# A change to a kernel

A Trainium2 kernel in Tile. Each change is traced through the code before it is run; then its result is given, and at the end why.

## The inputs

From the reference program:

~~~python
D_MODEL = 1024
BATCH = 1
SEQ = 256
DEPTH = 2
N_MIXERS = 2
N_RET_LAYERS = (DEPTH + 1) // 2
N_MLA_LAYERS = DEPTH // 2
MIX_WIDTH = D_MODEL
MEM_LEN = 256
MEM_HEADS = 4
MEM_HEAD_DIM = 64
MEM_WIDTH = MEM_HEADS * MEM_HEAD_DIM
TOK_WIDTH = MIX_WIDTH - MEM_WIDTH
RET_HEADS = 6
RET_DK = 128
RET_DV = TOK_WIDTH // RET_HEADS
RET_CHUNK = 128
RET_IN = 4 * TOK_WIDTH + MEM_WIDTH
MLA_HEADS = 6
MLA_NOPE = 64
MLA_ROPE = 32
MLA_DV = TOK_WIDTH // MLA_HEADS
MLA_Q_RANK = 256
MLA_KV_RANK = 128
MLA_IN = MLA_Q_RANK + MLA_KV_RANK + MLA_ROPE + MEM_WIDTH
MLA_SCALE = (MLA_NOPE + MLA_ROPE) ** -0.5
Q_BLOCK = 128
D_FF = 2816
FFN_RES_WEIGHT = 0.5
ROPE_THETA = 10000.0
NORM_EPS = 1e-6
kernel_name = "hybrid_retention_mla_memory_macaron_encoder"
_drawn_inputs = setup_inputs
def setup_inputs(seed: int = 0) -> dict:
    key = jax.random.key(seed)
    ks = jax.random.split(key, 17)
    f32 = jnp.float32
    def w(k, shape, fan_in):
        return jax.random.normal(k, shape, f32) * (fan_in ** -0.5)
    def gain(k, shape):
        return 1.0 + 0.02 * jax.random.normal(k, shape, f32)
    x = jax.random.normal(ks[0], (BATCH, SEQ, D_MODEL), f32)
    mem = jax.random.normal(ks[1], (BATCH, MEM_LEN, D_MODEL), f32)
    offsets = jax.random.randint(ks[2], (BATCH, 1), 0, 1024, dtype=jnp.int32)
    positions = (offsets + jnp.arange(SEQ, dtype=jnp.int32)[None, :]).astype(jnp.int32)
    base_decay = jnp.log(1.0 - 2.0 ** (-5.0 - jnp.arange(RET_HEADS, dtype=f32)))
    ret_log_decay = base_decay[None, None, :] * (1.0 + 0.05 * jax.random.normal(ks[10], (N_RET_LAYERS, 2, RET_HEADS), f32))
    return {
        "x": x,
        "mem": mem,
        "positions": positions,
        "norm_gains": gain(ks[3], (DEPTH, 6, D_MODEL)),
        "ffn_w_gu": w(ks[4], (DEPTH, 2, D_MODEL, 2 * D_FF), D_MODEL),
        "ffn_w_down": w(ks[5], (DEPTH, 2, D_FF, D_MODEL), D_FF),
        "w_o": w(ks[6], (DEPTH, MIX_WIDTH, D_MODEL), MIX_WIDTH),
        "mem_norm": gain(ks[7], (D_MODEL,)),
        "mem_w_kv": w(ks[8], (DEPTH, D_MODEL, 2 * MEM_WIDTH), D_MODEL),
        "ret_w_in": w(ks[9], (N_RET_LAYERS, D_MODEL, RET_IN), D_MODEL),
        "ret_log_decay": ret_log_decay,
        "ret_head_norm": gain(ks[11], (N_RET_LAYERS, RET_HEADS, RET_DV)),
        "mla_w_in": w(ks[12], (N_MLA_LAYERS, D_MODEL, MLA_IN), D_MODEL),
        "mla_q_norm": gain(ks[13], (N_MLA_LAYERS, MLA_Q_RANK)),
        "mla_kv_norm": gain(ks[14], (N_MLA_LAYERS, MLA_KV_RANK)),
        "mla_w_uq": w(ks[15], (N_MLA_LAYERS, MLA_Q_RANK, MLA_HEADS * (MLA_NOPE + MLA_ROPE)), MLA_Q_RANK),
        "mla_w_ukv": w(ks[16], (N_MLA_LAYERS, MLA_KV_RANK, MLA_HEADS * (MLA_NOPE + MLA_DV)), MLA_KV_RANK),
    }
def setup_inputs(seed=0):
    import zlib
    import numpy as np
    out = dict(_drawn_inputs(seed))
    spreads = {}
    factors = {'mem_norm': 7.669, 'ret_head_norm': 9.759, 'mla_q_norm': 5.77, 'mla_kv_norm': 3.926}
    for name, (base, spread) in spreads.items():
        noise = np.random.default_rng([zlib.crc32(name.encode()), seed]).standard_normal(out[name].shape)
        drawn = base * np.exp(spread * noise) if base else spread * noise
        out[name] = __import__('jax').numpy.asarray(drawn.astype(out[name].dtype))
    for name, factor in factors.items():
        out[name] = (out[name] * factor).astype(out[name].dtype)
    return out
~~~

## The kernel

This version passes the check below. Parts that the changes do not touch are left out, as marked.

~~~python
import math
from contextlib import ExitStack
import concourse.bass as bass
import concourse.tile as tile
from concourse import mybir
from concourse.masks import make_identity
from concourse._compat import with_exitstack
F32 = mybir.dt.float32
BF16 = mybir.dt.bfloat16
F32R = mybir.dt.float32r
I32 = mybir.dt.int32
AF = mybir.ActivationFunctionType
ALU = mybir.AluOpType
AX = mybir.AxisListType
P = 128
DM = 1024
KB = DM // P
FF = 2816
FC = 256
NFC = FF // FC
EPS = 1e-6
RH = 6
MH = 4
TWO_PI = 2.0 * math.pi
@with_exitstack
def kernel_body(ctx, tc, x, mem, positions, norm_gains, ffn_w_gu, ffn_w_down, w_o,
# ... lines 27 to 29 left out
    V, S, G, T = nc.vector, nc.scalar, nc.gpsimd, nc.tensor
    const = ctx.enter_context(tc.tile_pool(name="const", bufs=1))
    wp = ctx.enter_context(tc.tile_pool(name="wp", bufs=9))
    zp = ctx.enter_context(tc.tile_pool(name="zp", bufs=4))
    wk = ctx.enter_context(tc.tile_pool(name="wk", bufs=2))
    sm = ctx.enter_context(tc.tile_pool(name="sm", bufs=3))
    ps = ctx.enter_context(tc.tile_pool(name="ps", bufs=8, space=bass.MemoryType.PSUM))
    ctx.enter_context(tc.manual_schedule(engines={mybir.EngineType.PE}))
    def t2(name, n=512, dt=F32):
        return wk.tile([P, n], dt, name=name, tag="t2", bufs=7)
    def k1(name, n=256, dt=F32):
        return wk.tile([P, n], dt, name=name, tag="k1", bufs=13)
    def esm(name):
        return wk.tile([P, 512], F32, name=name, tag="e", bufs=5)
    def bank():
        return ps.tile([P, 512], F32, name="bank", tag="bank")
    def raw_tile():
        return wp.tile([P, 1024], F32, name="raw", tag="raw", bufs=5)
    def bcast(dst, src):
        nc.sync.dma_start(out=dst, in_=src.partition_broadcast(P))
    def gain_tile(src, tag):
        g = wk.tile([P, DM], F32, name=tag, tag=tag, bufs=1)
        bcast(g, src)
        return g
    def split(src, hi, lo):
        S.copy(out=hi, in_=src)
        V.tensor_tensor(out=lo, in0=src, in1=hi.bitcast(F32), op=ALU.subtract)
    def weights(src, cols):
        raw = raw_tile()
        dst = raw[:, :cols]
        if len(src.shape) == 3:
            dst = dst.rearrange("p (k n) -> p k n", k=src.shape[1])
        if len(src.shape) == 4:
            dst = dst.rearrange("p (k h n) -> p k h n", k=src.shape[1], h=src.shape[2])
            for k in range(src.shape[1]):
                nc.sync.dma_start(out=dst[:, k], in_=src[:, k])
        else:
            nc.sync.dma_start(out=dst, in_=src)
        wh = wp.tile([P, 1024], F32R, name="wh", tag="wh")
        wl = wp.tile([P, 1024], F32R, name="wl", tag="wl")
        split(raw[:, :cols], wh[:, :cols], wl[:, :cols])
        return wh, wl
    def mm3(dst, ah, al, bh, bl, start, stop):
        T.matmul(out=dst, lhsT=ah, rhs=bh, start=start, stop=False)
        T.matmul(out=dst, lhsT=ah, rhs=bl, start=False, stop=False)
        T.matmul(out=dst, lhsT=al, rhs=bh, start=False, stop=stop)
    def rsqrt(dst, src):
        G.tensor_tensor(out=dst, in0=src, in1=nhalf.broadcast_to(list(src.shape)), op=ALU.pow)
    def rstd_of(halves, scale, eps, tag):
        ss = sm.tile([P, 2], F32, name="ss", tag="ss")
        for i, h in enumerate(halves):
            junk = wk.tile([P, 512], BF16, name="junk", tag="junk", bufs=1)
            S.activation(out=junk[:, :h.shape[1]], in_=h, func=AF.Square, scale=scale,
                         accum_out=ss[:, i:i + 1])
        ms = sm.tile([P, 1], F32, name="ms", tag="ms")
        if len(halves) == 2:
            V.scalar_tensor_tensor(out=ms, in0=ss[:, 0:1], scalar=eps, in1=ss[:, 1:2],
                                   op0=ALU.add, op1=ALU.add)
        else:
            V.tensor_scalar(out=ms, in0=ss[:, 0:1], scalar1=eps, scalar2=None, op0=ALU.add)
        r = sm.tile([P, 1], F32, name=tag, tag=tag)
        rsqrt(r, ms)
        return r
    def transposes(srcs):
        tp = bank()
        for j, s in enumerate(srcs):
            T.transpose(out=tp[:s.shape[1], j * P:(j + 1) * P], in_=s, identity=ident)
        return tp
    def transposed(srcs, dsth, dstl):
        v = transposes(srcs)[:, :len(srcs) * P]
        split(v, dsth, dstl)
    def ztile():
        zh = zp.tile([P, KB * P], F32R, name="zh", tag="zh")
        zl = zp.tile([P, KB * P], F32R, name="zl", tag="zl")
        return zh, zl
    class Z:
        pass
    def halves(a):
        return [a[:, 0:512], a[:, 512:1024]]
    def pre(t, gain):
        z = Z()
        parts = []
        for i in range(2):
            p = t2("z")
            V.tensor_tensor(out=p, in0=halves(xt[t])[i], in1=halves(gain)[i], op=ALU.mult)
            parts.append(p)
        def put():
            z.h, z.l = ztile()
            for i in range(2):
                transposed([parts[i][:, j * P:(j + 1) * P] for j in range(4)], halves(z.h)[i], halves(z.l)[i])
            z.r = rstd_of(halves(xt[t]), 1.0 / 32.0, EPS, "rstd")
        z.put = put
        return z
    def post(t, accs, gain, half, next_gain):
        ys = []
        for i in range(2):
            y = t2("y")
            V.tensor_tensor(out=y, in0=accs[i], in1=halves(gain)[i], op=ALU.mult)
            ys.append(y)
        r = rstd_of(accs, 1.0 / 16.0 if half else 1.0 / 32.0, (4.0 if half else 1.0) * EPS, "prs")
        for i in range(2):
            xx = halves(xt[t])[i]
            V.scalar_tensor_tensor(out=xx, in0=ys[i], scalar=r, in1=xx, op0=ALU.mult, op1=ALU.add)
            if next_gain is None:
                nc.sync.dma_start(out=out[0, t * P:(t + 1) * P, i * 512:(i + 1) * 512], in_=xx)
        return None if next_gain is None else pre(t, next_gain)
    def ffn(l, j, zs, gains, extra=(), first=False):
        wgu, wd = ffn_w_gu[l, j], ffn_w_down[l, j]
        gu_w, d_w, act, at = {}, {}, {}, {}
        accs = [[None, None], [None, None]]
        extra = dict(extra)
        def load_gu(c):
            gu_w[c] = [weights(wgu[2 * u * P:(2 * u + 2) * P, :]
                               .rearrange("(k p) (h f) -> p k h f", p=P, h=2)[:, :, :, c * FC:(c + 1) * FC],
                               1024) for u in range(KB // 2)]
        def load_d(c):
            d_w[c] = [weights(wd[c * FC + b * P:c * FC + (b + 1) * P, :], 1024) for b in range(2)]
        def gu(t, c, part=None):
            z = zs[t]
            if c not in gu_w:
                load_gu(c)
            if part != 1:
                act[t, c] = bank()
            p = act[t, c]
            for k in range(KB) if part is None else range(part * 4, part * 4 + 4):
                wh, wl = gu_w[c][k // 2]
                n = slice((k % 2) * 512, (k % 2 + 1) * 512)
                m = slice(k * P, (k + 1) * P)
                mm3(p, z.h[:, m], z.l[:, m], wh[:, n], wl[:, n], k == 0, k == KB - 1)
            if part == 0:
                return
            s = k1("s")
            S.activation(out=s, in_=p[:, 0:FC], func=AF.Silu, scale=z.r)
            a = k1("a")
            V.scalar_tensor_tensor(out=a, in0=p[:, FC:2 * FC], scalar=z.r, in1=s,
                                   op0=ALU.mult, op1=ALU.mult)
            act[t, c] = a
        def tr(t, c):
            a = act.pop((t, c))
            ah, al = k1("ah", FC, F32R), k1("al", FC, F32R)
            transposed([a[:, 0:P], a[:, P:2 * P]], ah, al)
            at[t, c] = ah, al
        def down(t, c, hs=(0, 1)):
            if c not in d_w:
                load_d(c)
            ah, al = at[t, c]
            for i in hs:
                if c == 0:
                    accs[t][i] = bank()
                for b in range(2):
                    wh, wl = d_w[c][b]
                    n = slice(i * 512, (i + 1) * 512)
                    m = slice(b * P, (b + 1) * P)
                    mm3(accs[t][i], ah[:, m], al[:, m], wh[:, n], wl[:, n],
                        c == 0 and b == 0, c == NFC - 1 and b == 1)
        C = NFC - 1
        if first:
            gu(0, 0)
            zs[1].put()
            gu(1, 0, 0)
            tr(0, 0)
            gu(1, 0, 1)
            c0 = 1
            down(0, 0)
            tr(1, 0)
        else:
            gu(0, 0)
            gu(0, 1, 0)
# ... lines 198 to 233 left out
        gu(1, C, 1)
        z0 = post(0, accs[0], gain_post, True, next_gain)
        down(1, C - 1, (0,))
        tr(1, C)
        down(1, C - 1, (1,))
        down(1, C, (0,))
        if z0:
            z0.put()
        down(1, C, (1,))
        z1 = post(1, accs[1], gain_post, True, next_gain)
        return [z0, z1]
    class OutProj:
        def __init__(self, l, cs, order):
            self.l, self.cs, self.order, self.w = l, cs, order, {}
            self.accs = [None, None]
            self.done = [0, 0]
        def __call__(self, t, n=1, last=False, mid=None):
            blks = self.order[self.done[t]:self.done[t] + n]
            for k in blks:
# ... lines 253 to 267 left out
    class Mem:
        def __init__(self, l):
            self.l = l
        def load(self, mt):
            if mt == 0:
                self.gain = raw_tile()
# ... lines 274 to 284 left out
            self.parts = parts
        def put(self, mt):
            for i in range(2):
                tp = transposes([self.parts[i][:, j * P:(j + 1) * P] for j in range(4)])
                sub = lambda a: a.rearrange("p (j m) -> p j m", j=4)[:, :, mt * P:(mt + 1) * P]
                split(tp.rearrange("p (j m) -> p j m", j=4), sub(self.T[i][0]), sub(self.T[i][1]))
        def keys(self):
            self.w = [weights(mem_w_kv[self.l, 2 * u * P:(2 * u + 2) * P, :]
                              .rearrange("(k p) n -> p k n", p=P), 1024) for u in range(4)]
            self.mkT = wk.tile([P, 2, 256], F32, name="mkT", tag="mkT", bufs=1)
            p = bank()
            for b in range(2):
                for k in range(KB):
                    wh, wl = self.w[k // 2]
                    n = slice((k % 2) * 512 + b * P, (k % 2) * 512 + (b + 1) * P)
                    m = slice((k % 4) * 256, (k % 4 + 1) * 256)
                    th, tl = self.T[k // 4]
                    mm3(p[:, b * 256:(b + 1) * 256], wh[:, n], wl[:, n], th[:, m], tl[:, m],
                        k == 0, k == KB - 1)
            S.copy(out=self.mkT.rearrange("p b m -> p (b m)"), in_=p)
        def values(self):
            self.mv = wk.tile([P, 2, 256], F32, name="mv", tag="mvv", bufs=1)
            p = bank()
            for mt in range(2):
                for k in range(KB):
                    wh, wl = self.w[k // 2]
                    n = slice((k % 2) * 512 + 256, (k % 2) * 512 + 512)
                    m = slice((k % 4) * 256 + mt * P, (k % 4) * 256 + (mt + 1) * P)
                    th, tl = self.T[k // 4]
                    mm3(p[:, mt * 256:(mt + 1) * 256], th[:, m], tl[:, m], wh[:, n], wl[:, n],
                        k == 0, k == KB - 1)
            S.copy(out=self.mv.rearrange("p b m -> p (b m)"), in_=p)
    def put_T(o, cs, blk):
        for t in range(2):
            m = slice(blk * P, (blk + 1) * P)
            split(o[:, t * P:(t + 1) * P], cs[t][0][:, m], cs[t][1][:, m])
    class Head:
        def __init__(self, scale, q, k, v, rows, done):
            self.scale, self.q, self.k, self.v, self.rows, self.done = scale, q, k, v, rows, done
        def scores(self):
            sc = bank()
            for t in range(2):
                T.matmul(out=sc[:, t * 256:(t + 1) * 256], lhsT=self.q(t), rhs=self.k(), start=True, stop=True)
            v = sc.rearrange("p (n m) -> p n m", n=2)
            nb = sm.tile([P, 2], F32, name="nb", tag="nb")
            V.tensor_reduce(out=nb, in_=v, axis=AX.X, op=ALU.max)
            V.tensor_scalar(out=nb, in0=nb, scalar1=-self.scale, scalar2=None, op0=ALU.mult)
            e = self.e = esm("e")
            su = sm.tile([P, 2], F32, name="su", tag="su")
            for i in range(2):
                S.activation(out=e[:, i * 256:(i + 1) * 256], in_=v[:, i, :], func=AF.Exp, scale=self.scale,
                             bias=nb[:, i:i + 1], accum_out=su[:, i:i + 1])
            rs = sm.tile([P, 2], F32, name="rs", tag="rs")
            V.reciprocal(out=rs, in_=su)
            for i in range(2):
                V.tensor_scalar(out=e[:, i * 256:(i + 1) * 256], in0=e[:, i * 256:(i + 1) * 256],
                                scalar1=rs[:, i:i + 1], scalar2=None, op0=ALU.mult)
        def trans(self):
            tp = transposes([self.e[:, (t * 2 + m) * P:(t * 2 + m + 1) * P] for m in range(2) for t in range(2)])
            self.pT = esm("pT")
            S.copy(out=self.pT, in_=tp)
        def values(self):
            o, rows = self.done[0](), self.rows
            for m in range(2):
                T.matmul(out=o[rows, 0:256], lhsT=self.v(m), rhs=self.pT[:, m * 256:(m + 1) * 256],
                         start=m == 0, stop=m == 1)
            self.done[1](o)
    def mem_heads(mem_kv, qmT, cs):
        res = []
        for pr in range(2):
            hold = []
            def get(hold=hold):
                if not hold:
                    hold.append(bank())
                return hold[0]
            for hh in range(2):
                rows = slice(hh * 64, (hh + 1) * 64)
                res.append(Head(
                    64 ** -0.5,
                    lambda t, rows=rows, pr=pr: qmT[rows, pr, t * P:(t + 1) * P],
                    lambda rows=rows, pr=pr: mem_kv.mkT[rows, pr, :],
                    lambda m, c=(2 * pr + hh) * 64: mem_kv.mv[:, m, c:c + 64],
                    rows,
                    (get, (lambda o, pr=pr: put_T(o, cs, 6 + pr)) if hh else (lambda o: None))))
        return res
    def qm_tile():
        return wk.tile([P, 2, 256], F32, name="qmT", tag="qmT", bufs=1)
    def qm_put(qm, t, qmT):
        tp = transposes([qm[:, 0:P], qm[:, P:2 * P]])
        S.copy(out=qmT[:, :, t * P:(t + 1) * P], in_=tp[:, 0:256].rearrange("p (b q) -> p b q", b=2))
    def project(z, units, width, c0=0):
        p = bank()
        for k in range(KB):
            wh, wl, off = units[k]
            m = slice(k * P, (k + 1) * P)
            n = slice(off + c0, off + c0 + width)
            mm3(p[:, :width], z.h[:, m], z.l[:, m], wh[:, n], wl[:, n], k == 0, k == KB - 1)
        return p
    NI = 64 + 16
    def rope_angles():
        posi = sm.tile([P, 2], I32, name="posi", tag="posi", bufs=1)
        nc.sync.dma_start(out=posi, in_=positions.rearrange("o (t p) -> p (o t)", p=P))
        posf = sm.tile([P, 2], F32, name="posf", tag="posf", bufs=1)
        V.tensor_copy(out=posf, in_=posi)
# ... lines 389 to 412 left out
    def rope_tables(rr):
        v = rr.rearrange("p (w t n) -> p w t n", w=2, t=2)
        for t in range(2):
            for tabs, n0, n in ((rtab, 0, 64), (mtab, 64, 16)):
                tab = const.tile([P, 2, 2 * n], F32, name=f"tab{n}_{t}")
                S.activation(out=tab[:, :, n:2 * n], in_=v[:, :, t, n0:n0 + n], func=AF.Sin)
                V.tensor_copy(out=tab[:, 0, 0:n], in_=tab[:, 0, n:2 * n])
                V.tensor_scalar(out=tab[:, 1, 0:n], in0=tab[:, 1, n:2 * n], scalar1=-1.0, scalar2=None, op0=ALU.mult)
                tabs.append(tab)
    def rope(src, dst, heads, half, tab, tmp):
        c = tab[:, 0, :].unsqueeze(1).broadcast_to([P, heads, 2 * half])
        s0 = tab[:, 1, 0:half].unsqueeze(1).broadcast_to([P, heads, half])
        s1 = tab[:, 1, half:2 * half].unsqueeze(1).broadcast_to([P, heads, half])
        V.tensor_tensor(out=tmp[:, :, 0:half], in0=src[:, :, half:2 * half], in1=s0, op=ALU.mult)
        V.tensor_tensor(out=tmp[:, :, half:2 * half], in0=src[:, :, 0:half], in1=s1, op=ALU.mult)
        V.tensor_tensor(out=dst, in0=src, in1=c, op=ALU.mult)
        V.tensor_tensor(out=dst, in0=dst, in1=tmp, op=ALU.add)
    def heads_view(a, h):
        return a.rearrange("p (h d) -> p h d", h=h)
    def retention(zs, mkv, gains):
        w = ret_w_in[0]
        units = {}
        def load(key):
            if key in units:
                return units[key]
            kind, g = key
            res = []
            for u in range(4):
                rows = w[2 * u * P:(2 * u + 2) * P, :]
                if kind == "qm":
                    wh, wl = weights(rows[:, 3072:3328].rearrange("(k p) n -> p k n", p=P), 512)
                    width = 256
                else:
                    base = 0 if kind == "qk" else 1536
                    wh, wl = weights(rows[:, base:base + 1536].rearrange("(k p) (h f) -> p k h f", p=P, h=2)
                                     [:, :, :, g * 256:(g + 1) * 256], 1024)
                    width = 512
                res += [(wh, wl, 0), (wh, wl, width)]
            units[key] = res
            return res
        vs, gs, qkT, qr_, pTs, ypair, yns = {}, {}, {}, {}, {}, {}, {}
        cs = [None, None]
        def qk(g, t):
            p = project(zs[t], load(("qk", g)), 512)
            q = t2("qk")
            S.activation(out=q, in_=p, func=AF.Copy, scale=zs[t].r)
            qr, tmp = t2("qr"), t2("tmp")
            rope(heads_view(q, 4), heads_view(qr, 4), 4, 64, rtab[t], heads_view(tmp, 4))
            qr_[g, t] = qr
        def qk_put(g, t):
            if t == 0:
                qkT[g] = wk.tile([P, 4, 256], F32, name="qkT", tag="A", bufs=2)
            tp = transposes([qr_[g, t][:, j * P:(j + 1) * P] for j in range(4)])
            S.copy(out=qkT[g][:, :, t * P:(t + 1) * P], in_=heads_view(tp, 4))
        def vg(g, t):
# ... lines 468 to 472 left out
            rh = sm.tile([P, 1], F32, name="rh", tag="rh")
# ... lines 474 to 482 left out
        def distances():
            di = t2("di", 3 * P, I32)
            G.iota(out=di, pattern=[[1, 3 * P]], base=-P, channel_multiplier=-1)
            d = raw_tile()
            V.tensor_copy(out=d[:, 0:3 * P], in_=di)
            V.tensor_scalar(out=d[:, 384:512], in0=d[:, P:2 * P], scalar1=0.0, scalar2=None, op0=ALU.max)
            V.tensor_scalar(out=d[:, 512:640], in0=d[:, P:2 * P], scalar1=-1.0, scalar2=0.0, op0=ALU.mult, op1=ALU.max)
            dist.append(d)
        def decay(h):
            d = dist[0]
            dec = wk.tile([P, 3 * P], F32, name="dec", tag="dec", bufs=2)
            arg = dec[:, P:2 * P]
            V.tensor_scalar(out=arg, in0=d[:, 512:640], scalar1=lgb[:, RH + h:RH + h + 1], scalar2=None, op0=ALU.mult)
            V.scalar_tensor_tensor(out=arg, in0=d[:, 384:512], scalar=lgb[:, h:h + 1], in1=arg,
                                   op0=ALU.mult, op1=ALU.add)
            S.activation(out=dec[:, 0:P], in_=d[:, 0:P], func=AF.Exp, scale=nlgb[:, h:h + 1])
            S.activation(out=dec[:, 2 * P:3 * P], in_=d[:, 2 * P:3 * P], func=AF.Exp, scale=lgb[:, h:h + 1])
            S.activation(out=arg, in_=arg, func=AF.Exp)
            return dec
        def scores(g):
            for hh in range(2):
                dec = decay(2 * g + hh)
                sc = bank()
                for s in range(2):
                    T.matmul(out=sc[:, s * 256:(s + 1) * 256], lhsT=qkT[g][:, 2 + hh, s * P:(s + 1) * P],
                             rhs=qkT[g][:, hh, :], start=True, stop=True)
                pT = esm("pTr")
                for s in range(2):
                    V.scalar_tensor_tensor(out=pT[:, s * 256:(s + 1) * 256], in0=sc[:, s * 256:(s + 1) * 256],
                                           scalar=P ** -0.5, in1=dec[:, P - s * P:3 * P - s * P],
                                           op0=ALU.mult, op1=ALU.mult)
                pTs[g, hh] = pT
        def values(g):
            yp = bank()
            for hh in range(2):
                for t in range(2):
                    for s in range(2):
                        T.matmul(out=yp[:, t * 256 + hh * P:t * 256 + (hh + 1) * P],
                                 lhsT=pTs[g, hh][:, s * 256 + t * P:s * 256 + (t + 1) * P],
                                 rhs=vs[g, s][:, hh * P:(hh + 1) * P], start=s == 0, stop=s == 1)
            for t in range(2):
                mv_ = sm.tile([P, 2, 2], F32, name="mv", tag="mv")
                for hh in range(2):
                    st = sm.tile([P, 6], F32, name="st", tag="st")
                    V.bn_stats(out=st, in_=yp[:, t * 256 + hh * P:t * 256 + (hh + 1) * P])
                    V.bn_aggr(out=mv_[:, hh, :], in_=st)
                ve = sm.tile([P, 2], F32, name="ve", tag="ve")
                V.tensor_scalar(out=ve, in0=mv_[:, :, 1], scalar1=EPS, scalar2=None, op0=ALU.add)
                rs = sm.tile([P, 2], F32, name="lrs", tag="lrs")
                rsqrt(rs, ve)
                nm = sm.tile([P, 2], F32, name="nm", tag="nm")
                V.scalar_tensor_tensor(out=nm, in0=mv_[:, :, 0], scalar=-1.0, in1=rs, op0=ALU.mult, op1=ALU.mult)
                yn = k1("yn")
                for hh in range(2):
                    S.activation(out=yn[:, hh * P:(hh + 1) * P],
                                 in_=yp[:, t * 256 + hh * P:t * 256 + (hh + 1) * P],
                                 func=AF.Identity, scale=rs[:, hh:hh + 1], bias=nm[:, hh:hh + 1])
                V.tensor_tensor(out=yn, in0=yn, in1=gs[g, t], op=ALU.mult)
                yns[g, t] = yn
        def y_put(g, t):
            sl = slice(g * 256, (g + 1) * 256)
            yn = yns[g, t]
            transposed([yn[:, 0:P], yn[:, P:2 * P]], cs[t][0][:, sl], cs[t][1][:, sl])
        qms = {}
        def qm(t):
            p = project(zs[t], load(("qm", 0)), 256)
            qms[t] = k1("qm")
            S.activation(out=qms[t], in_=p[:, 0:256], func=AF.Copy, scale=zs[t].r)
# ... lines 551 to 561 left out
        M = mem_heads(mkv, qmT, cs)
# ... lines 563 to 599 left out
        W = OutProj(0, cs, [0, 1, 6, 7, 2, 3, 4, 5])
# ... lines 601 to 613 left out
        z0 = post(0, W.accs[0], gain_post, False, next_gain)
# ... lines 615 to 619 left out
    def mla(zs, mkv, gains):
        NQ = 416
        SC = 96 ** -0.5
        gc = wk.tile([P, 384], F32, name="gc", tag="dec", bufs=2)
        bcast(gc[:, 0:256], mla_q_norm[0])
        bcast(gc[:, 256:384], mla_kv_norm[0])
        qT = wk.tile([P, RH, 256], F32, name="mqT", tag="A", bufs=2)
        kT = wk.tile([P, RH, 256], F32, name="mkTT", tag="A", bufs=2)
        units, uq, ukv = [], [], []
        lats, qms, cTs, krs = {}, {}, {}, {}
        vv, qs_, ks_ = {}, {}, {}
        cs = [None, None]
        def lat(t):
            if not units:
                for k in range(KB):
                    wh, wl = weights(mla_w_in[0, k * P:(k + 1) * P, :], 672)
                    units.append((wh, wl, 0))
            p = project(zs[t], units, NQ)
            la = lats[t] = t2("lat", NQ)
            S.activation(out=la, in_=p[:, :NQ], func=AF.Copy, scale=zs[t].r)
            cn = t2("cn", 384)
            for a, b, sc, tag in ((0, 256, 1.0 / 16.0, "rq"), (256, 384, 128 ** -0.5, "rkv")):
                r = rstd_of([la[:, a:b]], sc, EPS, tag)
                V.scalar_tensor_tensor(out=cn[:, a:b], in0=la[:, a:b], scalar=r, in1=gc[:, a:b],
                                       op0=ALU.mult, op1=ALU.mult)
            kr = krs[t] = wk.tile([P, 32], F32, name="kr", tag="kr", bufs=2)
            krt = wk.tile([P, 96], F32, name="krt", tag="krt", bufs=2)
            rope(heads_view(la[:, 384:416], 1), heads_view(kr, 1), 1, 16, mtab[t], heads_view(krt[:, 0:32], 1))
            lats[t] = cn
        def lat_put(t):
            cTs[t] = [k1("cT", 256, F32R) for _ in range(4)]
            cn = lats[t]
            transposed([cn[:, j * P:(j + 1) * P] for j in range(2)], cTs[t][0], cTs[t][1])
            transposed([cn[:, 256:384]], cTs[t][2][:, 0:P], cTs[t][3][:, 0:P])
        def qm(t):
            p = project(zs[t], units, 256, NQ)
            qms[t] = k1("qm")
            S.activation(out=qms[t], in_=p[:, 0:256], func=AF.Copy, scale=zs[t].r)
        def up_q(t, i):
            if not uq:
                uq.extend(weights(mla_w_uq[0, k * P:(k + 1) * P, :], 576) for k in range(2))
            p = bank()
            for k in range(2):
                wh, wl = uq[k]
                m = slice(k * P, (k + 1) * P)
                n = slice(i * 288, (i + 1) * 288)
                mm3(p[:, :288], cTs[t][0][:, m], cTs[t][1][:, m], wh[:, n], wl[:, n], k == 0, k == 1)
            qs = qs_[t, i] = wk.tile([P, 3, 96], F32, name="qs", tag="s2", bufs=2)
            S.copy(out=qs, in_=heads_view(p[:, :288], 3))
            tmp = wk.tile([P, 96], F32, name="krt", tag="krt", bufs=2)
            rope(qs[:, :, 64:96], qs[:, :, 64:96], 3, 16, mtab[t], heads_view(tmp, 3))
        def q_put(t, i):
            tp = transposes([qs_[t, i][:, j, :] for j in range(3)])
            S.copy(out=qT[0:96, 3 * i:3 * i + 3, t * P:(t + 1) * P], in_=heads_view(tp[0:96, 0:384], 3))
        def up_kv(t, i):
            if not ukv:
                ukv.extend(weights(mla_w_ukv[0, :, j * 576:(j + 1) * 576], 576) for j in range(2))
            p = bank()
            n0 = i * 384
            for a, b in ((n0, min(n0 + 384, 576)), (max(n0, 576), n0 + 384)):
                if a < b:
                    wh, wl = ukv[a // 576]
                    c = a % 576
                    mm3(p[:, a - n0:b - n0], cTs[t][2][:, 0:P], cTs[t][3][:, 0:P], wh[:, c:c + b - a],
                        wl[:, c:c + b - a], True, True)
            pv = heads_view(p[:, 0:384], 2)
            ks = ks_[t, i] = wk.tile([P, 2, 96], F32, name="ks", tag="s2", bufs=2)
            S.copy(out=ks[:, :, 0:64], in_=pv[:, :, 0:64])
            V.tensor_copy(out=ks[:, :, 64:96], in_=krs[t].unsqueeze(1).broadcast_to([P, 2, 32]))
            vv[t, i] = k1("v")
            S.copy(out=heads_view(vv[t, i], 2), in_=pv[:, :, 64:192])
        def k_put(t, i):
            tp = transposes([ks_[t, i][:, j, :] for j in range(2)])
            S.copy(out=kT[0:96, 2 * i:2 * i + 2, t * P:(t + 1) * P], in_=heads_view(tp[0:96, 0:256], 2))
        mkv.keys()
        mkv.values()
        lat(0)
        qm(0)
        zs[1].put()
        qmT = qm_tile()
        qm_put(qms[0], 0, qmT)
        lat(1)
        lat_put(0)
        qm(1)
        up_q(0, 0)
        up_q(0, 1)
        qm_put(qms[1], 1, qmT)
        cs[:] = [ztile(), ztile()]
        M = mem_heads(mkv, qmT, cs)
        up_kv(0, 0)
        q_put(0, 0)
        lat_put(1)
        M[0].scores()
        up_kv(0, 1)
        q_put(0, 1)
        k_put(0, 0)
        up_q(1, 0)
        up_kv(0, 2)
        k_put(0, 1)
        M[1].scores()
        up_q(1, 1)
        q_put(1, 0)
        k_put(0, 2)
        M[0].trans()
        up_kv(1, 0)
        q_put(1, 1)
        M[2].scores()
        up_kv(1, 1)
        gain_post, next_gain = gains()
        k_put(1, 0)
        M[1].trans()
        M[0].values()
        up_kv(1, 2)
        k_put(1, 1)
        M[3].scores()
        M[1].values()
        M[2].trans()
        k_put(1, 2)
        def head(h):
            return Head(SC, lambda t: qT[0:96, h, t * P:(t + 1) * P], lambda: kT[0:96, h, :],
                        lambda m: vv[m, h // 2][:, (h % 2) * P:(h % 2 + 1) * P], slice(0, P),
                        (bank, lambda o: put_T(o, cs, h)))
        H = M + [head(h) for h in range(RH)]
        W = OutProj(1, cs, [6, 7, 0, 1, 2, 3, 4, 5])
        for i in range(4, 10):
            H[i].scores()
            if i >= 6:
                W(0, 1)
            H[i - 1].trans()
            H[i - 2].values()
        W(0, 1)
        W(1, 2)
        H[9].trans()
        H[8].values()
        W(0, 1)
        W(1, 1)
        H[9].values()
        W(1, 1)
        W(0, 2, True)
        z0 = post(0, W.accs[0], gain_post, False, next_gain)
        W(1, 2)
        W(1, 2, True, z0.put)
        z1 = post(1, W.accs[1], gain_post, False, next_gain)
        return [z0, z1]
    ident = const.tile([P, P], F32, name="ident")
    nhalf = const.tile([P, 1], F32, name="nhalf")
    xt = [const.tile([P, DM], F32, name=f"x{t}") for t in range(2)]
    for t in range(2):
        for i in range(2):
            nc.sync.dma_start(out=halves(xt[t])[i], in_=x[0, t * P:(t + 1) * P, i * 512:(i + 1) * 512])
        if t == 0:
            g0 = gain_tile(norm_gains[0, 0], "gpre")
    make_identity(nc, ident)
    V.memset(nhalf, -0.5)
    S.activation(out=sm.tile([P, 1], F32, name="warm", tag="ms"), in_=nhalf, func=AF.Silu)
    def gpre(l, j):
        return gain_tile(norm_gains[l, j], "gpre")
    def gpost(l, j):
        return gain_tile(norm_gains[l, j], "gpost")
    zs = [pre(0, g0), pre(1, g0)]
    lgb = const.tile([P, 2 * RH], F32, name="lgb")
    nlgb = const.tile([P, RH], F32, name="nlgb")
    mtab, rtab = [], []
    angles = []
    def tables():
        angles.append(rope_angles())
    def tables2():
        rope_tables(angles.pop())
        bcast(lgb, ret_log_decay[0].rearrange("a h -> (a h)"))
        V.tensor_scalar(out=nlgb, in0=lgb[:, RH:2 * RH], scalar1=-1.0, scalar2=None, op0=ALU.mult)
    def mem_extra(m):
        def first():
            m.load(0)
        def second():
            m.put(0)
            m.load(1)
        def third():
            m.put(1)
        return {6: first, 7: second, 8: third}
    zs[0].put()
    m0 = Mem(0)
    zs = ffn(0, 0, zs, lambda: (gpost(0, 1), gpre(0, 2)), {3: tables, 4: tables2, **mem_extra(m0)}, first=True)
    zs = retention(zs, m0, lambda: (gpost(0, 3), gpre(0, 4)))
    zs = ffn(0, 1, zs, lambda: (gpost(0, 5), gpre(1, 0)))
    m1 = Mem(1)
    zs = ffn(1, 0, zs, lambda: (gpost(1, 1), gpre(1, 2)), mem_extra(m1))
    zs = mla(zs, m1, lambda: (gpost(1, 3), gpre(1, 4)))
    ffn(1, 1, zs, lambda: (gpost(1, 5), None))
_INS = ['x', 'mem', 'positions', 'norm_gains', 'ffn_w_gu', 'ffn_w_down', 'w_o', 'mem_norm', 'mem_w_kv',
        'ret_w_in', 'ret_log_decay', 'ret_head_norm', 'mla_w_in', 'mla_q_norm', 'mla_kv_norm',
        'mla_w_uq', 'mla_w_ukv']
_OUTS = [((1, 256, 1024), 'float32')]
def kernel(**inputs):
# ... lines 813 to 819 left out
    ins = {name: _np.ascontiguousarray(inputs[name]) for name in _INS}
    def inv(dim):
        e = _np.arange(0, dim, 2, dtype=_np.float32) / _np.float32(dim)
        return _np.float32(1.0) / _np.power(_np.float32(10000.0), e)
    ins["inv_freq"] = _np.concatenate([inv(128), inv(32)]).astype(_np.float32)
    for name, a in ins.items():
        arrays[f"in_{name}_dram"] = a
        args.append(nc.dram_tensor(f"in_{name}_dram", a.shape, _mybir.dt.from_np(a.dtype), kind="ExternalInput").ap())
    for i, (shape, dtype) in enumerate(_OUTS):
        dt = _mybir.dt.from_np(_np.dtype(dtype))
        args.append(nc.dram_tensor(f"out_{i}_dram", shape, dt, kind="ExternalOutput").ap())
# ... lines 831 to 836 left out
~~~

## The check

Each version is built for the chip and then run in the instruction-level simulator with its race detector on. The run must end, and the outputs must be finite and agree with the reference within bounds. A version can fail by a data race, a semaphore race, a deadlock, NaN or inf, wrong values, a read of memory that it has not written, or a refusal by the build. The simulator fills memory that was never written with NaN and refuses most reads of bytes that still belong to an earlier tile. Tile gives a tile its slot at its first write; tiles of one tag take their slots in the order in which the code first writes them, while other ready work may be reordered; a deadlock over slots is found when the kernel is built. The race detector takes semaphore waits and drains, with what follows from them, as order. Queue order serves between TensorE's matmuls and transposes, except in the row-tile case below; on another engine it does not order a compute instruction's write after an earlier compute instruction's read, whatever the distance. It also counts as data races, when nothing orders them, two engines on one PSUM bank and 32-partition quadrant, reads included; two matmuls from different row tiles of one tiling mode into one bank and quadrant; and two Pool instructions in which different Q7 cores both read or both write the same 16 partitions, the cores being counted from each operand's start partition. A wait on an engine's compute instruction covers its earlier compute instructions. Most reads of SBUF or PSUM bytes last written under another tensor's name are refused, padding included.

## Change 1, to the kernel above

~~~diff
--- before.py
+++ after.py
@@ -1,5 +1,5 @@
 import math
-from contextlib import ExitStack
+from contextlib import ExitStack, nullcontext
 import concourse.bass as bass
 import concourse.tile as tile
 from concourse import mybir
@@ -54,7 +54,7 @@
     def split(src, hi, lo):
         S.copy(out=hi, in_=src)
         V.tensor_tensor(out=lo, in0=src, in1=hi.bitcast(F32), op=ALU.subtract)
-    def weights(src, cols):
+    def load_raw(src, cols):
         raw = raw_tile()
         dst = raw[:, :cols]
         if len(src.shape) == 3:
@@ -65,10 +65,17 @@
                 nc.sync.dma_start(out=dst[:, k], in_=src[:, k])
         else:
             nc.sync.dma_start(out=dst, in_=src)
+        return raw
+    def split_raw(raw, cols, pieces=1):
         wh = wp.tile([P, 1024], F32R, name="wh", tag="wh")
         wl = wp.tile([P, 1024], F32R, name="wl", tag="wl")
-        split(raw[:, :cols], wh[:, :cols], wl[:, :cols])
+        n = cols // pieces
+        for i in range(pieces):
+            sl = slice(i * n, (i + 1) * n)
+            split(raw[:, sl], wh[:, sl], wl[:, sl])
         return wh, wl
+    def weights(src, cols):
+        return split_raw(load_raw(src, cols), cols)
     def mm3(dst, ah, al, bh, bl, start, stop):
         T.matmul(out=dst, lhsT=ah, rhs=bh, start=start, stop=False)
         T.matmul(out=dst, lhsT=ah, rhs=bl, start=False, stop=False)
@@ -113,11 +120,12 @@
             p = t2("z")
             V.tensor_tensor(out=p, in0=halves(xt[t])[i], in1=halves(gain)[i], op=ALU.mult)
             parts.append(p)
-        def put():
+        def put(after=None):
             z.h, z.l = ztile()
             for i in range(2):
                 transposed([parts[i][:, j * P:(j + 1) * P] for j in range(4)], halves(z.h)[i], halves(z.l)[i])
-            z.r = rstd_of(halves(xt[t]), 1.0 / 32.0, EPS, "rstd")
+            with tc.issue_after(after) if after else nullcontext():
+                z.r = rstd_of(halves(xt[t]), 1.0 / 32.0, EPS, "rstd")
         z.put = put
         return z
     def post(t, accs, gain, half, next_gain):
@@ -133,15 +141,17 @@
             if next_gain is None:
                 nc.sync.dma_start(out=out[0, t * P:(t + 1) * P, i * 512:(i + 1) * 512], in_=xx)
         return None if next_gain is None else pre(t, next_gain)
-    def ffn(l, j, zs, gains, extra=(), first=False):
+    def gu_src(wgu, c, u):
+        return (wgu[2 * u * P:(2 * u + 2) * P, :]
+                .rearrange("(k p) (h f) -> p k h f", p=P, h=2)[:, :, :, c * FC:(c + 1) * FC])
+    def ffn(l, j, zs, gains, extra=(), first=None):
         wgu, wd = ffn_w_gu[l, j], ffn_w_down[l, j]
         gu_w, d_w, act, at = {}, {}, {}, {}
         accs = [[None, None], [None, None]]
+        silu = [None]
         extra = dict(extra)
         def load_gu(c):
-            gu_w[c] = [weights(wgu[2 * u * P:(2 * u + 2) * P, :]
-                               .rearrange("(k p) (h f) -> p k h f", p=P, h=2)[:, :, :, c * FC:(c + 1) * FC],
-                               1024) for u in range(KB // 2)]
+            gu_w[c] = [weights(gu_src(wgu, c, u), 1024) for u in range(KB // 2)]
         def load_d(c):
             d_w[c] = [weights(wd[c * FC + b * P:c * FC + (b + 1) * P, :], 1024) for b in range(2)]
         def gu(t, c, part=None):
@@ -159,7 +169,7 @@
             if part == 0:
                 return
             s = k1("s")
-            S.activation(out=s, in_=p[:, 0:FC], func=AF.Silu, scale=z.r)
+            silu[0] = S.activation(out=s, in_=p[:, 0:FC], func=AF.Silu, scale=z.r).ins
             a = k1("a")
             V.scalar_tensor_tensor(out=a, in0=p[:, FC:2 * FC], scalar=z.r, in1=s,
                                    op0=ALU.mult, op1=ALU.mult)
@@ -184,6 +194,7 @@
                         c == 0 and b == 0, c == NFC - 1 and b == 1)
         C = NFC - 1
         if first:
+            gu_w[0] = [split_raw(r, 1024, 2 if i == 0 else 1) for i, r in enumerate(first)]
             gu(0, 0)
             zs[1].put()
             gu(1, 0, 0)
@@ -238,7 +249,7 @@
         down(1, C - 1, (1,))
         down(1, C, (0,))
         if z0:
-            z0.put()
+            z0.put(silu[0])
         down(1, C, (1,))
         z1 = post(1, accs[1], gain_post, True, next_gain)
         return [z0, z1]
@@ -302,10 +313,11 @@
                     mm3(p[:, b * 256:(b + 1) * 256], wh[:, n], wl[:, n], th[:, m], tl[:, m],
                         k == 0, k == KB - 1)
             S.copy(out=self.mkT.rearrange("p b m -> p (b m)"), in_=p)
-        def values(self):
-            self.mv = wk.tile([P, 2, 256], F32, name="mv", tag="mvv", bufs=1)
+        def values(self, mts=(0, 1)):
+            if 0 in mts:
+                self.mv = wk.tile([P, 2, 256], F32, name="mv", tag="mvv", bufs=1)
             p = bank()
-            for mt in range(2):
+            for mt in mts:
                 for k in range(KB):
                     wh, wl = self.w[k // 2]
                     n = slice((k % 2) * 512 + 256, (k % 2) * 512 + 512)
@@ -313,7 +325,8 @@
                     th, tl = self.T[k // 4]
                     mm3(p[:, mt * 256:(mt + 1) * 256], th[:, m], tl[:, m], wh[:, n], wl[:, n],
                         k == 0, k == KB - 1)
-            S.copy(out=self.mv.rearrange("p b m -> p (b m)"), in_=p)
+            a, b = mts[0], mts[-1] + 1
+            S.copy(out=self.mv[:, a:b, :], in_=heads_view(p[:, a * 256:b * 256], b - a))
     def put_T(o, cs, blk):
         for t in range(2):
             m = slice(blk * P, (blk + 1) * P)
@@ -664,7 +677,9 @@
                 m = slice(k * P, (k + 1) * P)
                 n = slice(i * 288, (i + 1) * 288)
                 mm3(p[:, :288], cTs[t][0][:, m], cTs[t][1][:, m], wh[:, n], wl[:, n], k == 0, k == 1)
-            qs = qs_[t, i] = wk.tile([P, 3, 96], F32, name="qs", tag="s2", bufs=2)
+            if i == 0:
+                qs_[t] = t2("qs", 576)
+            qs = qs_[t, i] = heads_view(qs_[t][:, i * 288:(i + 1) * 288], 3)
             S.copy(out=qs, in_=heads_view(p[:, :288], 3))
             tmp = wk.tile([P, 96], F32, name="krt", tag="krt", bufs=2)
             rope(qs[:, :, 64:96], qs[:, :, 64:96], 3, 16, mtab[t], heads_view(tmp, 3))
@@ -683,7 +698,9 @@
                     mm3(p[:, a - n0:b - n0], cTs[t][2][:, 0:P], cTs[t][3][:, 0:P], wh[:, c:c + b - a],
                         wl[:, c:c + b - a], True, True)
             pv = heads_view(p[:, 0:384], 2)
-            ks = ks_[t, i] = wk.tile([P, 2, 96], F32, name="ks", tag="s2", bufs=2)
+            if i == 0:
+                ks_[t] = t2("ks", 576)
+            ks = ks_[t, i] = heads_view(ks_[t][:, i * 192:(i + 1) * 192], 2)
             S.copy(out=ks[:, :, 0:64], in_=pv[:, :, 0:64])
             V.tensor_copy(out=ks[:, :, 64:96], in_=krs[t].unsqueeze(1).broadcast_to([P, 2, 32]))
             vv[t, i] = k1("v")
@@ -692,48 +709,47 @@
             tp = transposes([ks_[t, i][:, j, :] for j in range(2)])
             S.copy(out=kT[0:96, 2 * i:2 * i + 2, t * P:(t + 1) * P], in_=heads_view(tp[0:96, 0:256], 2))
         mkv.keys()
-        mkv.values()
         lat(0)
         qm(0)
         zs[1].put()
+        mkv.values((0,))
+        lat(1)
+        lat_put(0)
         qmT = qm_tile()
         qm_put(qms[0], 0, qmT)
-        lat(1)
-        lat_put(0)
         qm(1)
         up_q(0, 0)
         up_q(0, 1)
+        lat_put(1)
         qm_put(qms[1], 1, qmT)
+        up_kv(0, 0)
+        up_kv(0, 1)
         cs[:] = [ztile(), ztile()]
         M = mem_heads(mkv, qmT, cs)
-        up_kv(0, 0)
+        M[0].scores()
+        up_kv(0, 2)
+        up_q(1, 0)
+        up_q(1, 1)
+        M[1].scores()
         q_put(0, 0)
-        lat_put(1)
-        M[0].scores()
-        up_kv(0, 1)
         q_put(0, 1)
         k_put(0, 0)
-        up_q(1, 0)
-        up_kv(0, 2)
-        k_put(0, 1)
-        M[1].scores()
-        up_q(1, 1)
-        q_put(1, 0)
-        k_put(0, 2)
-        M[0].trans()
         up_kv(1, 0)
-        q_put(1, 1)
-        M[2].scores()
         up_kv(1, 1)
         gain_post, next_gain = gains()
+        M[0].trans()
+        k_put(0, 1)
+        up_kv(1, 2)
+        mkv.values((1,))
+        k_put(0, 2)
+        M[1].trans()
+        M[2].scores()
+        q_put(1, 0)
+        q_put(1, 1)
         k_put(1, 0)
-        M[1].trans()
+        k_put(1, 1)
         M[0].values()
-        up_kv(1, 2)
-        k_put(1, 1)
         M[3].scores()
-        M[1].values()
-        M[2].trans()
         k_put(1, 2)
         def head(h):
             return Head(SC, lambda t: qT[0:96, h, t * P:(t + 1) * P], lambda: kT[0:96, h, :],
@@ -741,34 +757,56 @@
                         (bank, lambda o: put_T(o, cs, h)))
         H = M + [head(h) for h in range(RH)]
         W = OutProj(1, cs, [6, 7, 0, 1, 2, 3, 4, 5])
-        for i in range(4, 10):
-            H[i].scores()
-            if i >= 6:
-                W(0, 1)
-            H[i - 1].trans()
-            H[i - 2].values()
-        W(0, 1)
-        W(1, 2)
+        H[2].trans()
+        H[1].values()
+        H[4].scores()
+        H[3].trans()
+        H[5].scores()
+        H[2].values()
+        H[6].scores()
+        H[4].trans()
+        H[3].values()
+        W(0)
+        H[7].scores()
+        H[5].trans()
+        H[4].values()
+        W(1)
+        H[8].scores()
+        H[6].trans()
+        H[5].values()
+        W(0)
+        H[9].scores()
+        H[7].trans()
+        H[6].values()
+        W(0)
+        H[8].trans()
+        H[7].values()
+        W(1)
+        W(0)
         H[9].trans()
         H[8].values()
-        W(0, 1)
-        W(1, 1)
+        W(0, 2)
         H[9].values()
-        W(1, 1)
+        W(1)
         W(0, 2, True)
         z0 = post(0, W.accs[0], gain_post, False, next_gain)
-        W(1, 2)
+        W(1, 3)
         W(1, 2, True, z0.put)
         z1 = post(1, W.accs[1], gain_post, False, next_gain)
         return [z0, z1]
     ident = const.tile([P, P], F32, name="ident")
     nhalf = const.tile([P, 1], F32, name="nhalf")
     xt = [const.tile([P, DM], F32, name=f"x{t}") for t in range(2)]
-    for t in range(2):
-        for i in range(2):
-            nc.sync.dma_start(out=halves(xt[t])[i], in_=x[0, t * P:(t + 1) * P, i * 512:(i + 1) * 512])
-        if t == 0:
-            g0 = gain_tile(norm_gains[0, 0], "gpre")
+    def load_x(t, i):
+        nc.sync.dma_start(out=halves(xt[t])[i], in_=x[0, t * P:(t + 1) * P, i * 512:(i + 1) * 512])
+    g0 = wk.tile([P, DM], F32, name="gpre", tag="gpre", bufs=1)
+    for i in range(2):
+        load_x(0, i)
+        bcast(halves(g0)[i], norm_gains[0, 0, i * 512:(i + 1) * 512])
+    first = [load_raw(gu_src(ffn_w_gu[0, 0], 0, u), 1024) for u in range(2)]
+    for i in range(2):
+        load_x(1, i)
+    first += [load_raw(gu_src(ffn_w_gu[0, 0], 0, u), 1024) for u in range(2, 4)]
     make_identity(nc, ident)
     V.memset(nhalf, -0.5)
     S.activation(out=sm.tile([P, 1], F32, name="warm", tag="ms"), in_=nhalf, func=AF.Silu)
@@ -776,7 +814,9 @@
         return gain_tile(norm_gains[l, j], "gpre")
     def gpost(l, j):
         return gain_tile(norm_gains[l, j], "gpost")
-    zs = [pre(0, g0), pre(1, g0)]
+    zs = [pre(0, g0)]
+    zs[0].put()
+    zs.append(pre(1, g0))
     lgb = const.tile([P, 2 * RH], F32, name="lgb")
     nlgb = const.tile([P, RH], F32, name="nlgb")
     mtab, rtab = [], []
@@ -796,9 +836,8 @@
         def third():
             m.put(1)
         return {6: first, 7: second, 8: third}
-    zs[0].put()
     m0 = Mem(0)
-    zs = ffn(0, 0, zs, lambda: (gpost(0, 1), gpre(0, 2)), {3: tables, 4: tables2, **mem_extra(m0)}, first=True)
+    zs = ffn(0, 0, zs, lambda: (gpost(0, 1), gpre(0, 2)), {3: tables, 4: tables2, **mem_extra(m0)}, first=first)
     zs = retention(zs, m0, lambda: (gpost(0, 3), gpre(0, 4)))
     zs = ffn(0, 1, zs, lambda: (gpost(0, 5), gpre(1, 0)))
     m1 = Mem(1)
~~~

### Trace

1. Hunks, in order.
 - `nullcontext` import.
 - `weights` becomes `load_raw` plus `split_raw(raw, cols, pieces)`. Tags `raw` (5 slots), `wh` and `wl` (9 each).
 - `put(after=None)` wraps `rstd_of` in `tc.issue_after`.
 - `gu_src` is factored out, `first` becomes a list of raw tiles, and `silu[0]` holds an instruction.
 - `gu_w[0]` is filled from `first`; `z0.put(silu[0])`.
 - `Mem.values(mts)` can run one memory tile at a time; tags `mvv` and `bank`, and it reads `self.w` and `self.T`.
 - `qs` and `ks` move from tag `s2` to one 576-wide `t2` tile per `t`.
 - The `mla` order changes: `mkv.values()` goes, replaced by `mkv.values((0,))` after `zs[1].put()` and `mkv.values((1,))` after `up_kv(1, 2)`.
 - The head loop is unrolled with new `W` counts.
 - Start-up loads of x, gain and the first raw tiles are reordered, and `zs[0].put()` moves up.

2. `load_raw`/`split_raw`. For `pieces=1`, n = cols and one slice covers all of it, as before. For `pieces=2`, n = 512 and slices 0:512 and 512:1024 cover the 1024 columns. Every byte the matmuls read is written under the names `wh` and `wl`.

3. Start-up. Does holding four raw tiles exceed the `raw` tag? `first` has 2 + 2 = 4 tiles against `bufs=5`, and `split_raw` reads all four before `gu(0, 0)`. The next raw comes from `load_d` or `load_gu`, after those splits in code. `g0` is written in halves 0:512 and 512:1024 by `bcast`, and `pre` reads the same halves. `zs[0].put()` needs `ident` and `nhalf`, whose writes (`make_identity(nc, ident)`, `V.memset(nhalf, -0.5)`) stand before it. Nothing breaks here.

4. `issue_after`. `silu[0]` is assigned in every `gu` that completes, and the last before `z0.put` is `gu(1, C, 1)`. That Silu waits on earlier PE work only, and nothing before it reads `z0.r`. So the extra edge on ScalarE makes no cycle in the printed lines. The middle of `ffn` is left out, but the edge only points backward in code.

5. `t2` tag: width 576 instead of 512 costs 7 × 64 × 4 = 1792 bytes, and the removed `s2` tag gives back 2 × 288 × 4 = 2304 bytes. So space falls. Slots in `mla`: z parts of tile 1 (2), then la, cn of `lat(0)` give 4. `zs[1].put()` frees the two parts, and `lat(1)` adds 2. After that qs(0), ks(0), qs(1) and ks(1) join cn(1) at most, five of seven. Keys `qs_[t]` and `qs_[t, i]` differ, and i = 0 runs first for each t. `i * 192` for i = 2 ends at 576, and `i * 288` for i = 1 ends at 576. Fits.

6. `k1` tag, 13 slots: qm 1, cT 4, qm 1, cT 4, then three v for t = 0 make 13. The 14th, `up_kv(1, 0)`, comes after `qm_put(qms[0], ...)`, so a slot is free. The remaining two take slots of qm(1) and cT(0), last read by `up_q(0, 1)` and `up_kv(0, 2)`.

7. `values` in pieces: `mts=(0,)` writes p columns 0:256 and copies `mv[:, 0:1, :]`; `mts=(1,)` writes 256:512 of a new bank and copies `mv[:, 1:2, :]`. `heads_view(..., 1)` gives [P,1,256], matching. `M[0].values()` comes after both copies, so `mv` is fully written before its read.

8. Weight slots in `mla`. `values` takes `wh, wl = self.w[k // 2]`, the four pairs that `keys` made with `for u in range(4)`. How long do they live now? The last reader is `mkv.values((1,))`, after `up_kv(1, 2)`. Meanwhile `lat(0)` runs `for k in range(KB): wh, wl = weights(mla_w_in[0, k * P:(k + 1) * P, :], 672)`, eight more pairs, each still to be read by `qm(0)`, `lat(1)` and `qm(1)`.
 The tag `wh` has no own `bufs`, so it takes the pool's: `wp = ... bufs=9`.
 By hand: `keys` fills slots 1 to 4. `lat(0)` k = 0 takes 5, k = 1 takes 6, k = 4 takes 9. For k = 5 there is no slot. Freeing one needs either a `self.w` pair (released after `values((1,))`) or units[0] (released after `qm(1)`).

9. Can something free a slot anyway? `project` in `lat(0)` loops k = 0..7 into one bank, so its matmul at k = 5 needs the tenth pair. PE is in `manual_schedule(engines={mybir.EngineType.PE})`, so `qm(1)` and `values((1,))` stand behind that matmul in code order. The order of the `bank` tag says the same: the bank of `values((1,))` is first written after the bank of `lat_put(0)`, whose transposes need the finished `lat(0)`. So the tenth `wh` waits for a release that depends on matmuls behind its own consumer. That is a cycle.

10. Was it so before? There `mkv.keys()` and `mkv.values()` both preceded `lat(0)`, so the four pairs were released and eight of nine slots sufficed. The count agrees with the 9, and the moved call is what breaks it. `wp` is not touched by any hunk. Retention still calls `values` through left-out lines with the default `(0, 1)`.

11. Remaining places, briefly. `W(0)` counts 1+1+1+1+2+2 = 8 and `W(1)` 1+1+1+3+2 = 8. Block order 6, 7, 0, ... is met: blk 6 needs M[1], done before the first `W(0)`; blk 7 needs M[3], done before the first `W(0)` too; blk 0 needs H[4], done before the third. `OutProj.__call__` is partly left out and is not judged. Tag `e` has five slots: e0, e1, pT0, pT1, e2 at most before `M[0].values()`, with e0 and e1 freed by their `trans`.

12. Weighing. One fault stands: 4 + 8 = 12 weight pairs simultaneously live on a nine-slot tag, with every release behind the blocked matmul. It holds on every schedule and does not hang on an unseen line. Slots are settled when the kernel is built, so the forecast is that the build reports a deadlock over the `wh`/`wl` slots, before any value is computed.

Verdict before the run: it deadlocks (chance of passing: 3 in 100).

### Result

The version deadlocked.

~~~text
DeadlockException: Deadlock detected!
Tile wh_6592 (needed by I-6594, InstTensorCopy from kernel.py::55) is waiting for a slot of tag 'wh' (without tag= or offset=, a tile's tag is its name) of pool 'wp' (bufs=9); all of that tag's slots are held by wh_6487, wh_6493, wh_6499, wh_6505, wh_6562, wh_6568, wh_6574, wh_6580, wh_6586.
Tile raw_6888 (needed by I-6889, InstDMACopy from kernel.py::67) is waiting for a slot of tag 'raw' (without tag= or offset=, a tile's tag is its name) of pool 'wp' (bufs=5); all of that tag's slots are held by raw_6590, raw_6596, raw_6602, raw_6832, raw_6838.
Tile gpost_8208 (needed by I-8209, InstDMACopy from kernel.py::49) is waiting for a slot of tag 'gpost' (without tag= or offset=, a tile's tag is its name) of pool 'wk' (bufs=1); all of that tag's slots are held by gpost_7021.
If the tiles on a line above must be live at the same time, raise bufs= for their tag or give some of them another tag.
  line 870, in kernel: with _tile.TileContext(nc) as tc:
~~~

## Trying a fix

Steps 8 and 9 found this: wh_6592 is the sixth `units` load, and the nine holders are the four `self.w` pairs and five of `units`. Both `values` halves read all four pairs, so both must precede `lat(0)`. The raw_6888 and gpost_8208 waits likely follow from it.

~~~diff
--- before.py
+++ after.py
@@ -710,8 +710,8 @@
             S.copy(out=kT[0:96, 2 * i:2 * i + 2, t * P:(t + 1) * P], in_=heads_view(tp[0:96, 0:256], 2))
         mkv.keys()
+        mkv.values()
         lat(0)
         qm(0)
         zs[1].put()
-        mkv.values((0,))
         lat(1)
         lat_put(0)
@@ -741,5 +741,4 @@
         k_put(0, 1)
         up_kv(1, 2)
-        mkv.values((1,))
         k_put(0, 2)
         M[1].trans()
~~~

With `values` finished first, only the eight `units` pairs must coexist on nine slots, and no tile grows. The rest of the new `mla` order was hidden by the deadlock: recounted, `e` stays within its five slots, `k1` reuses `qm` and `cT`, and `W` keeps at most five output weight pairs between tiles. The left-out `OutProj` lines remain the chief risk, a modest one. Chance of passing: 87 in 100.

The patched version passed the check.

The run confirms that finishing `mkv.values()` before `lat(0)` removes the deadlock; the patched version was not run on a chip. It cures the fault but gives up the later places of both halves, so `mts` is now left at its default in `mla`. "So both must precede `lat(0)`" holds for four `self.w` and eight `units` pairs on nine slots. The `W` count assumes one pair per block, which left-out lines decide.

## Why change 1 failed

The rule comes from the code and the message: a tag's live tiles must fit its `bufs`, and a release cannot come from a matmul that stands behind the blocked one in the PE order fixed by `manual_schedule`. The passing kernel called `mkv.values()` directly after `mkv.keys()`, so the four pairs were released before the slots ran out.

On a chip. The build stops while the instructions are being ordered, so no program exists and nothing reaches a chip.

The trace in hindsight. Steps 8 and 9 decided it, and the tile at k = 5 is the one that the message names first.

Step 5's "join cn(1) at most, five of seven" is a bound, not the peak: in code order `lat_put(1)` reads cn(1) before `up_kv(0, 0)` first writes ks(0), and `q_put(0, 1)` reads qs(0) before `up_kv(1, 0)` first writes ks(1), so in that order at most three of the five are live at once. It changes nothing, as five would fit seven too.

Step 6 names no right reader for qm(1): `qm_put(qms[1], 1, qmT)` is its last, and it too stands before `up_kv(1, 0)`. Step 4 rested partly on left-out lines of `ffn`, and its "waits on earlier PE work only" is false: the Silu also reads `z.r`, which `rsqrt` writes on GpSimd. That write too stands earlier in the code, so the edge still points backward.

The patched version keeps the `issue_after` edge, the 576-wide `t2` tiles and the unrolled head order, and it passed, so none of them held a second fault for this check.

To carry over. When a call that reads a tile is moved behind the first writes of other tiles of the same tag, count the tiles live between its first write and its new last reader against that tag's bufs, and check whether the release waits for work that depends on the blocked instruction or stands behind it in a fixed engine order.
